# A change to a kernel

A Trainium2 kernel in Tile. Each change is traced through the code before it is run; then its result is given, and at the end why.

## The inputs

From the reference program:

~~~python
D_MODEL = 1024
BATCH = 1
SEQ = 2048
DEPTH = 2
N_MIXERS = 4
BLOCK_Q = 128
LN_EPS = 1e-5
RMS_EPS = 1e-6
DN_ALPHA = (2 * DEPTH) ** 0.25
DN_BETA = (8 * DEPTH) ** -0.25
ROPE_THETA = 500000.0
ROPE_FRACTION = 4
FOX_HEADS = 8
FOX_HEAD_DIM = D_MODEL // FOX_HEADS
DSA_HEADS = 8
DSA_HEAD_DIM = D_MODEL // DSA_HEADS
DSA_ROPE_DIM = DSA_HEAD_DIM // ROPE_FRACTION
DSA_NOPE_DIM = DSA_HEAD_DIM - DSA_ROPE_DIM
DSA_KV_RANK = 128
IDX_HEADS = 8
IDX_DIM = 64
IDX_ROPE_DIM = IDX_DIM // ROPE_FRACTION
TOPK_MAX = 256
RWKV_HEAD_DIM = 64
RWKV_HEADS = D_MODEL // RWKV_HEAD_DIM
RWKV_DECAY_LORA = 64
RWKV_AAA_LORA = 64
RWKV_GN_EPS = 64e-5
RET_HEADS = 4
RET_HEAD_DIM = D_MODEL // RET_HEADS
RET_CHUNK = 128
RET_THETA = 10000.0
kernel_name = 'hybrid_fox_dsa_rwkv7_retnet_trunk'
_drawn_inputs = setup_inputs
def setup_inputs(seed: int = 0) -> dict:
    key = jax.random.key(seed)
    keys = iter(jax.random.split(key, 40))
    D = D_MODEL
    f32 = jnp.float32
    def nrm(shape, scale):
        return jax.random.normal(next(keys), shape, f32) * scale
    def unif(shape, lo, hi):
        return jax.random.uniform(next(keys), shape, f32, lo, hi)
    w_s = D ** -0.5
    o_s = D ** -0.5 * DN_BETA
    fox_width = 3 * FOX_HEADS * FOX_HEAD_DIM + FOX_HEADS + D
    dsa_width = (DSA_HEADS * DSA_HEAD_DIM + DSA_KV_RANK + DSA_ROPE_DIM
                 + IDX_HEADS * IDX_DIM + IDX_DIM + IDX_HEADS + D)
    return {
        'x': nrm((BATCH, SEQ, D), 1.0),
        'ln_g': 1.0 + nrm((DEPTH, D), 0.02),
        'ln_b': nrm((DEPTH, D), 0.02),
        'fox_w_in': nrm((D, fox_width), w_s),
        'fox_b_f': unif((FOX_HEADS,), 1.0, 5.0),
        'fox_w_out': nrm((D, D), o_s),
        'dsa_w_in': nrm((D, dsa_width), w_s),
        'dsa_kv_norm_g': 1.0 + nrm((DSA_KV_RANK,), 0.02),
        'dsa_w_uk': nrm((DSA_HEADS, DSA_KV_RANK, DSA_NOPE_DIM), DSA_KV_RANK ** -0.5),
        'dsa_w_uv': nrm((DSA_HEADS, DSA_KV_RANK, DSA_HEAD_DIM), DSA_KV_RANK ** -0.5),
        'dsa_w_out': nrm((D, D), o_s),
        'rwkv_mu': unif((6, D), 0.0, 1.0),
        'rwkv_w_in': nrm((D, 4 * D), w_s),
        'rwkv_w0': unif((D,), -6.0, -1.0),
        'rwkv_w_lora_a': nrm((D, RWKV_DECAY_LORA), w_s),
        'rwkv_w_lora_b': nrm((RWKV_DECAY_LORA, D), 0.5 * RWKV_DECAY_LORA ** -0.5),
        'rwkv_a0': nrm((D,), 0.5),
        'rwkv_a_lora_a': nrm((D, RWKV_AAA_LORA), w_s),
        'rwkv_a_lora_b': nrm((RWKV_AAA_LORA, D), 0.5 * RWKV_AAA_LORA ** -0.5),
        'rwkv_k_k': 0.85 + nrm((D,), 0.05),
        'rwkv_k_a': 1.0 + nrm((D,), 0.05),
        'rwkv_r_k': nrm((RWKV_HEADS, RWKV_HEAD_DIM), 0.1),
        'rwkv_gn_g': 1.0 + nrm((D,), 0.02),
        'rwkv_gn_b': nrm((D,), 0.02),
        'rwkv_w_out': nrm((D, D), o_s),
        'ret_w_in': nrm((D, 4 * D), w_s),
        'ret_gn_g': 1.0 + nrm((D,), 0.02),
        'ret_w_out': nrm((D, D), o_s),
    }
def setup_inputs(seed=0):
    import zlib
    import numpy as np
    out = dict(_drawn_inputs(seed))
    spreads = {}
    factors = {'dsa_kv_norm_g': 8.0}
    for name, (base, spread) in spreads.items():
        noise = np.random.default_rng([zlib.crc32(name.encode()), seed]).standard_normal(out[name].shape)
        drawn = base * np.exp(spread * noise) if base else spread * noise
        out[name] = jnp.asarray(drawn.astype(out[name].dtype))
    for name, factor in factors.items():
        out[name] = (out[name] * factor).astype(out[name].dtype)
    return out
~~~

## The kernel

This version passes the check below. Parts that the changes do not touch are left out, as marked.

~~~python
from contextlib import ExitStack, contextmanager
from functools import partial
from itertools import islice
from statistics import NormalDist
import numpy as np
import concourse.bass as bass
import concourse.tile as tile
from concourse import mybir
F32 = mybir.dt.float32
R = mybir.dt.float32r
BF = mybir.dt.bfloat16
I32 = mybir.dt.int32
F16 = mybir.dt.float16
OP = mybir.AluOpType
AF = mybir.ActivationFunctionType
AX = mybir.AxisListType
# ... lines 17 to 20 left out
NT = S // 128
# ... lines 22 to 30 left out
LN_EPS = 1e-5
RMS_EPS = 1e-6
NEG = -1e30
MARK = -float(2 ** 101)
NITER = 9
SHIFT = 14.0
TCA = {"schedule_with_timeline_sim": True}
GROUPS = ((7, 6, 5, 4, 3, 2), (11, 10, 9, 8), (15, 14, 13, 12))
CUTS = ((3, False, False), (1, True, False), (2, True, True))
# ... lines 40 to 46 stand in the diff
        "M": 2432, "pad1": 3200, "pad2": 896, "pad3": 4096, "P": 4096, "A": 4096, "X": 4096}
TURNED = ("PT", "PU", "PX")
PS_BUFS = {"S": 3, "T": 2, "U": 2, "O": 1}
UTAGS = "SUSUS"
QTAGS = "SSU"
CTAGS = "TTO"
YT = "SO", "SU"
ORD = ((2, 3, 1, 0), (1, 0, 3, 2))
HOLD = 36
BACK = 2
MERGE = 2
JOBS = 3
FIRSTK = (("QS", 1024), ("QS", 1024)), (("RW", 512), ("RW", 512), ("K", 1024))
ROOMS = ((("QS", (4, 5, 3)), ("QS", (6, 7)), ("W", (2, 1, 10))),
         (("M", (8, 9)), ("W", (12,)), ("W", (13,)), ("W", (14,)), ("W", (15,)), ("W", (11,))))
SUMS = "acdcbad"
FTAGS = "STUSTUS"
SCAN = 2
# ... lines 65 to 73 left out
PACE = 2, 3
MID = (5, 6, 7)
FST = (1, 0)
def _angles(rot):
# ... lines 78 to 80 left out
    return np.cos(ang).T.astype(np.float32), np.sin(ang).T.astype(np.float32)
# ... lines 82 to 115 left out
def lay_out(inp):
# ... lines 117 to 120 left out
    fw = a["fox_w_in"]
# ... lines 122 to 124 left out
    o["fw"] = mtiles(np.concatenate([fw[:, 0:2048], fw[:, 3080:4104], fw[:, 2048:3072]], 1))
# ... lines 126 to 128 left out
    dw = a["dsa_w_in"]
    q, ckv, kr, qi, ki, wi, gate = np.split(dw, np.cumsum([1024, 128, 32, 512, 64, 8]), axis=1)
# ... lines 131 to 141 left out
    o["dw"] = mtiles(np.concatenate([t0, t1, t2, ckv] + qr + [qn, gate], 1))
# ... lines 143 to 150 left out
def trunk(tc, A, out, taps=None):
    nc = tc.nc
    with ExitStack() as ctx:
        K = Trunk(ctx, tc, A, out)
# ... lines 155 to 158 left out
        with K.phase(0):
            K.load_wo(0)
            K.load_ln(0)
            first, second, rest = K.dsa_jobs()
# ... lines 163 to 180 left out
    for job in jobs:
# ... lines 182 to 185 left out
    for k, (jobs, lo, hi) in enumerate(((main, 0.0, 1.0), (side, start, end))):
        total, done = sum(c for c, _ in jobs), 0.0
        for i, (c, job) in enumerate(jobs):
# ... lines 189 to 191 left out
class Trunk:
    def __init__(self, ctx, tc, A, out):
        self.tc, self.nc, self.A, self.out = tc, tc.nc, A, out
        nc = self.nc
        self.sb = ctx.enter_context(tc.tile_pool(name="sb", bufs=1))
        self.ps = ctx.enter_context(tc.tile_pool(name="ps", bufs=1, space=bass.MemoryType.PSUM))
# ... lines 198 to 200 left out
        for name, shape in (("q1", q), ("k1", k), ("v1", v), ("q2", q), ("kn", [768, 2, S]), ("kr", [32, 2, S]),
                            ("v2", v)):
            self.scr[name] = tc.dram_tile(shape, F16, name="scr_" + name)
        for name, shape in (("cum", [H, S]), ("rel", [H, S]), ("g1", t), ("og1", t), ("g2", t), ("og2", t),
                            ("x1", [S, 1024]), ("xh", [2, 4, 128, 1024]),
                            ("xl", [2, 4, 128, 1024]), ("qis", t), ("kis", [128, S]), ("lath", [128, S]),
                            ("latl", [128, S])):
# ... lines 208 to 210 left out
        self.zt = self.sb.tile([128, 4, len(sum(GROUPS, ()))], F32, name="ztab")
        marks = self.sb.tile([128, 3], F32, name="marks")
        self.mark, self.ones, self.kvg = (marks[:, i:i + 1] for i in range(3))
        self.scales = self.sb.tile([128, 18], F32, name="scales")
# ... lines 215 to 222 left out
        self.most = self.zt.rearrange("p a b -> p (a b)")
        self.powers = self.sb.tile([128, 2, 18], F32, name="powers")
        self.wi = self.flog
        self.acc_i = self.unit_i = 0
        self.turn = self.scoring = False
        self.later = []
    def constants(self):
        nc, A = self.nc, self.A
# ... lines 231 to 234 left out
    def t(self, tag, shape, dt=F32):
        self.uid += 1
        pool, bufs = (self.pool, self.bufs) if tag in self.bufs else (self.sb, BUFS)
        return pool.tile(shape, dt, name=f"{tag}_{self.uid}", tag=tag, bufs=bufs[tag])
# ... lines 239 to 247 left out
    def e(self, shape, dt=F32):
        return self.t("E", shape, dt)
# ... lines 250 to 256 left out
    def ps_tile(self, tag):
        self.uid += 1
        return self.ps.tile([128, 512], F32, name=f"{tag}_{self.uid}", tag=tag, bufs=PS_BUFS[tag])
# ... lines 260 to 264 left out
    def unit(self):
        self.unit_i += 1
        return self.psum(UTAGS[self.unit_i % len(UTAGS)])
    def mm3(self, o, lh, ll, rh, rl, start, stop):
        mm = self.nc.tensor.matmul
        first = mm(o, lh, rh, start=start, stop=False, skip_group_check=True)
        mm(o, lh, rl, start=False, stop=False, skip_group_check=True)
        mm(o, ll, rh, start=False, stop=stop, skip_group_check=True)
        return first
    def sub(self, eng, o, a, b):
        eng.tensor_tensor(out=o, in0=a, in1=b, op=OP.subtract)
    def split(self, hi, lo, src, eng=None):
        self.nc.scalar.activation(hi, src, AF.Copy)
        self.sub(eng or self.nc.gpsimd, lo, src, hi)
    def weights(self, src):
        hi, lo = self.t("W", [128, 8, 128], R), self.t("W", [128, 8, 128], R)
        for s in (0, 4):
            raw = self.t("RW", [128, 4, 128])
            self.nc.sync.dma_start(raw.rearrange("p k c -> p (k c)"), src[:, s * 128:s * 128 + 512])
            self.split(hi[:, s:s + 4], lo[:, s:s + 4], raw)
        return hi, lo
    def proj(self, w, X, chunks, evac):
        wh, wl = w
        for ch in chunks:
            ps = self.acc()
            for kt in range(8):
                xh, xl = X[kt // 4, ch]
                op = self.mm3(ps, wh[:, kt], wl[:, kt], xh[:, kt % 4], xl[:, kt % 4], kt == 0, kt == 7)
                if kt == 0:
                    self.lead = op
            evac(ps, ch)
    def to_dram(self, name, row0, func=AF.Copy, scale=1.0):
        def evac(ps, ch):
            o = self.e([128, 512])
            self.nc.scalar.activation(o, ps, func, scale=scale)
            self.nc.sync.dma_start(self.scr[name][row0:row0 + 128, ch * 512:(ch + 1) * 512], o)
        return evac
    def planes(self, out, src, scale):
        nc = self.nc
        nc.scalar.activation(out[0], src, AF.Copy, scale=scale)
        nc.vector.scalar_tensor_tensor(out[1], src, scale, out[0], op0=OP.mult, op1=OP.subtract)
    def pair(self, tag="E"):
        t = self.t(tag, [128, 2, 512], F16)
        return t, (t[:, 0], t[:, 1])
    def largest(self, out, src):
        return self.nc.vector.tensor_reduce(out, src, axis=AX.X, op=OP.max, apply_absolute_value=True)
    def across(self, cols, out, tag="O"):
        nc, V = self.nc, self.nc.vector
        n = cols.shape[-1]
        ps = self.ps_tile(tag)
        turn = nc.tensor.transpose(ps[:n, :128], cols, self.ident)
        if self.lead:
            self.follow(turn, self.lead, "no product waits for sizes")
        top = self.tiny(1)
        V.tensor_reduce(top[:n], ps[:n, :128], axis=AX.X, op=OP.max)
        nc.tensor.matmul(ps[:, 128:128 + n], top[:n, :1].to_broadcast([n, 128]), self.ident[:n, :n],
                         start=True, stop=True)
        V.tensor_scalar(out, ps[:, 128:128 + n], 1e-15, None, op0=OP.max)
    def power(self, i, n):
        V = self.nc.vector
        s, inv = (self.powers[:, x, i:i + n] for x in range(2))
        V.tensor_scalar(inv.bitcast(I32), inv.bitcast(I32), 0x7f800000, None, op0=OP.bitwise_and)
# ... lines 327 to 361 stand in the diff
        cut(1, a22)
        self.sub(P, a21, a11, a21)
        cut(2, a21)
        self.sub(P, a11, a22, a11)
        self.sub(P, a22, a12, a11)
        cut(3, a22)
        cut(4, a11)
        cut(5, a12)
        if m == 24:
            ff = self.e([128, 2, 4, 8])
            nc.sync.dma_start(ff.rearrange("p a k c -> p (a k c)"), self.A["ff"])
            nc.scalar.activation(ff, ff, AF.Copy, scale=s)
            for i, half in ((0, 0), (1, 0), (3, 1), (5, 1)):
                self.split(blocks[i][:, 0, :, 128:], blocks[i][:, 1, :, 128:], ff[:, half])
        return blocks
# ... lines 377 to 400 stand in the diff
                self.sub(V, b11, b12, b11)
            elif i == 2:
                self.sub(V, b12, b22, b12)
            elif i == 4:
# ... lines 405 to 437 stand in the diff
        for i in range(7):
            name = SUMS[i]
            new = name not in sums
            if new:
                sums[name] = self.ps_tile(FTAGS[self.acc_i % 7])[:, :n]
                self.acc_i += 1
# ... lines 444 to 450 stand in the diff
                    if tiles:
                        js, to = slice(j * 128, (j + 1) * 128), ps[:, a * wd:a * wd + more]
                        op = self.mm3(to, xh[:, k, js], xl[:, k, js], wh[:, k, :more], wl[:, k, :more], start, stop)
                    else:
                        op = self.mm3(ps, wh[:, k], wl[:, k], xh[:, k], xl[:, k], start, stop)
                    if a == k == 0:
                        self.lead = op
                    elif new and k == 0:
                        self.follow(op, self.lead, "the first clears the bank")
# ... lines 460 to 465 left out
            elif i == 4:
                V.tensor_tensor(out=main(u), in0=main(ps), in1=main(u), op=OP.add)
                z = self.e([128, 512])[:, :n]
                V.tensor_tensor(out=main(z), in0=main(sums["d"]), in1=main(u), op=OP.add)
                y = self.e([128, 512])[:, :n]
                V.tensor_tensor(out=y, in0=sums["c"], in1=u, op=OP.add)
                nc.gpsimd.tensor_tensor(out=main(z), in0=main(z), in1=main(v), op=OP.add)
                evac(y, 0, 1)
            elif i == 5:
                evac(ps, 0, 0)
                evac(z, 1, 1)
            elif i == 6:
                V.tensor_tensor(out=main(u), in0=main(ps), in1=main(u), op=OP.add)
                evac(u, 1, 0)
            yield
    def fox_proj(self):
        nc, A, V = self.nc, self.A, self.nc.vector
# ... lines 483 to 496 stand in the diff
                nc.scalar.activation(o, src, AF.Silu, scale=f)
                nc.sync.dma_start(self.scr["g1"][row + 128 * i:row + 128 * i + 128,
                                                 (2 * p + c) * 512:(2 * p + c + 1) * 512], o)
            def side(src, i, c):
                t, parts = self.pair("SC")
                self.planes(parts, src, f)
                r, ch = row + 128 * i, 2 * p + c
                to = self.scr["q1"][ch, r:r + 128] if out == "cq" else \
                    self.scr["k1"][r:r + 128, :, ch * 512:(ch + 1) * 512]
                nc.sync.dma_start(to, t)
            if out == "v":
                def value(tiles, src, i, c):
                    n, o = len(tiles), 8 * p + 4 * c + tiles[0]
                    t = self.t("SC", [128, n, 2, 128], F16)
                    src = src.rearrange("p (j d) -> p j d", j=n)
                    self.planes((t[:, :, 0], t[:, :, 1]), src[:, :, :128], f)
                    nc.sync.dma_start(self.scr["v1"][m % 8 + i][:, o:o + n], t)
                    if m == 24 and i == 0:
                        V.tensor_scalar(self.flog[:, o:o + n], src[:, :, 128:], f2, None, op0=OP.mult)
                if m == 24:
                    f2 = self.tiny(1, "tz")
                    V.tensor_tensor(out=f2, in0=winv, in1=xinv, op=OP.mult)
# ... lines 519 to 640 stand in the diff
                                           (lg, wq2, rt * DH ** -0.5), (lg, wt, rt), (g, wuv, 128.0))):
                V.tensor_tensor(out=z[:, i:i + 1], in0=u, in1=v, op=OP.mult)
                V.tensor_scalar(z[:, i:i + 1], z[:, i:i + 1], f, None, op0=OP.mult)
# ... lines 644 to 664 stand in the diff
        nc.sync.dma_start(bf, self.A["fb"].to_broadcast([128, 8]))
        W = NT * 8
        scratch = self.t("QS", [128, 1024])
        z, e, t, u, p, ls, off, onesm = (scratch[:, i * W:(i + 1) * W] for i in range(8))
        off = off.rearrange("p (a b) -> p a b", b=8)
        nc.vector.tensor_tensor(out=z.rearrange("p (a b) -> p a b", b=8), in0=self.flog,
                                in1=bf[:, None, :].to_broadcast([128, NT, 8]), op=OP.add)
        nc.scalar.activation(e, z, AF.Abs)
        nc.scalar.activation(e, e, AF.Exp, scale=-1.0)
        nc.vector.tensor_scalar(u, e, 2.0, None, op0=OP.add)
        nc.vector.reciprocal(u, u)
# ... lines 676 to 687 left out
        nc.sync.dma_start(tri, self.A["tri"])
        nc.tensor.matmul(c1[:, :W], tri, ls, start=True, stop=True)
        nc.tensor.matmul(c2[:, :W], onesm, ls, start=True, stop=True)
# ... lines 691 to 693 left out
        nc.vector.tensor_tensor(out=z.rearrange("p (b a) -> p a b", b=8),
                                in0=c1[:, :W].rearrange("p (a b) -> p a b", b=8), in1=off, op=OP.add)
        tp = self.acc()
        nc.tensor.transpose(tp[:, :W], z, self.ident)
        row = self.e([128, W])
        nc.vector.tensor_copy(row, tp[:, :W])
        nc.sync.dma_start(self.scr["cum"].rearrange("h (a p) -> (h a) p", p=128), row)
# ... lines 701 to 704 left out
        nc.vector.tensor_scalar(rel, row, -1.0, ref, op0=OP.mult, op1=OP.add)
        nc.vector.tensor_scalar(rel, rel, self.scale("both", 0), None, op0=OP.mult)
        nc.sync.dma_start(self.scr["rel"].rearrange("h (a p) -> (h a) p", p=128), rel)
    def attention(self, layer):
        self.turns, self.turnq, self.half_i = [], [], 1
        self.sums = self.t("N", [128, NCH, 32])
# ... lines 711 to 718 left out
        kv, jobs = self.load_kv(layer, 0)
        soon = ORD[layer][0] // 2 + 1
        nxt = self.load_chunk(layer, *seq[0])
        for job in jobs[:soon]:
            job()
        jobs, per = jobs[2:2 + soon] + jobs[soon:2] + jobs[2 + soon:], 1
        wait, due = [], 0
        for n, (h, c) in enumerate(seq):
# ... lines 727 to 731 left out
            if n % NCH == 1 and h + 1 < H:
                kv, jobs = self.load_kv(layer, h + 1)
                per = -(-len(jobs) // (JOBS * (NCH - 1)))
            for half in range(2):
                late, turned = len(wait), 0
                pieces = sum(len(self.cuts((4 * c + 2 * half + i + 1) * 128, 512)) for i in range(2))
                for i, j in enumerate((2 * half, 2 * half + 1)):
# ... lines 739 to 749 left out
                    if n % NCH or n == 0:
                        for job in jobs[:per]:
                            job()
                        jobs = jobs[per:]
# ... lines 754 to 759 left out
            self.gate(cs)
# ... lines 761 to 764 left out
    def load_masks(self, rooms):
        for tag, tiles in rooms:
            room, o = self.t(tag, [128, S + 384 if tag == "M" else S], BF), 0
            for t in tiles:
# ... lines 769 to 774 left out
                else:
                    load = self.nc.sync.dma_start(m, self.scr["mask"][t][:, :n])
                    if self.turns:
                        self.follow(load, self.turns[-1], "what comes first is loaded first")
    def load_kv(self, layer, h):
        nc = self.nc
        st = {"layer": layer}
        rooms = FIRSTK[layer] if h == 0 else (("K", 1024), ("K", 1024))
        st["k"] = []
        def key(s):
            while sum(n for _, n in rooms[:len(st["k"])]) < s + 1024:
                tag, n = rooms[len(st["k"])]
                a = sum(n for _, n in rooms[:len(st["k"])])
                to = self.t(tag, [128, 2, n], F16)
# ... lines 789 to 792 left out
                st["k"].append(to)
                for b in range(a, a + n, 512):
                    st[b] = to[:, :, b - a:b - a + 512]
        def value(s):
            if s == 0:
                st["v"] = self.t("V", [128, NT, 2, 128], F16)
            t = s // 128
            v = self.scr["v2" if layer else "v1"][h]
            (nc.sync if h else nc.scalar).dma_start(st["v"][:, t:t + 8], v[:, t:t + 8])
        return st, [partial(f, s) for f in (key, value) for s in range(0, S, 1024)]
# ... lines 803 to 809 stand in the diff
            return cs
        if self.rel[0] != h:
            self.rel = h, [self.t("W", [128, 1024]) for _ in range(2)]
            for a, t in enumerate(self.rel[1]):
                nc.sync.dma_start(t, self.scr["rel"][h:h + 1, a * 1024:a * 1024 + 1024].to_broadcast([128, 1024]))
        cs["rel"] = self.rel[1]
        return cs
    def gate(self, cs):
        nc = self.nc
        layer, h, c = cs["layer"], cs["h"], cs["c"]
        g = cs["gate"] = self.e([128, 512])
        nc.sync.dma_start(g, self.scr["g2" if layer else "g1"][h * 128:(h + 1) * 128, c * 512:(c + 1) * 512])
        r = self.tiny(4)
        nc.vector.tensor_scalar(r, cs["l"], self.scale("v", layer), None, op0=OP.mult)
        nc.vector.reciprocal(r, r)
        ps = self.ps_tile("T")
# ... lines 826 to 828 left out
    def qk_tile(self, cs, j, i):
# ... lines 830 to 834 left out
        if at == 0:
            cs["row"] = self.t("PR", [128, S])
            if c < MERGE or i:
                cs["pair"] = self.t("PP", [128, 2 * S], F16)
        off = 2 * i * (n - 128) if c < MERGE else 0
        row = cs["row"][:, at:at + n]
        pair = cs["pair"][:, off:off + 2 * n] if c < MERGE or i else None
        mn = None
        for a, b in self.cuts(n, 512):
# ... lines 844 to 848 left out
            self.mm3(sc[:, :w], qh, ql, kh, kl, True, True)
# ... lines 850 to 852 left out
            for lo, bias in self.biases(cs, qt, a, b):
                hi = lo + bias.shape[-1]
                m2 = self.tiny(1)
                nc.vector.tensor_tensor_reduce(out=row[:, lo:hi], in0=sc[:, lo - a:hi - a], in1=bias,
                                               op0=OP.add, op1=OP.min, scale=-1.0, scalar=3e38 if mn is None else mn,
# ... lines 858 to 869 left out
        nc.scalar.activation(row, row, AF.Exp, bias=up, scale=neg, accum_out=cs["l"][:, j:j + 1])
# ... lines 871 to 875 left out
        hi, lo = (pair.rearrange("p (k a q) -> p a k q", a=2, q=128)[:, x] for x in range(2))
        row = row.rearrange("p (k q) -> p k q", q=128)
# ... lines 878 to 886 left out
        ps = self.ps_tile("T")[:, :(b - a) * 128]
        for k in range(a, b):
            nc.tensor.transpose(ps[:, (k - a) * 128:(k - a + 1) * 128], row[:, k * 128:(k + 1) * 128], self.ident)
        ps = ps.rearrange("p (k q) -> p k q", q=128)
        hi, lo = (turned[:, 2 * a + x:2 * b:2] for x in range(2))
        nc.scalar.activation(hi, ps, AF.Copy)
        self.sub(nc.vector, lo, ps, hi)
    def cuts(self, n, least=256):
        ends = [0, *range(512, n, 512), n]
# ... lines 896 to 903 left out
    def pv_tile(self, part, kt):
        nc = self.nc
        cs, half = part["cs"], part["half"]
        c, last = cs["c"], 4 * cs["c"] + 2 * half + 1
        first = part is cs["halves"][0]
# ... lines 909 to 911 left out
        to = cs["O"][:, half * 256 + o:half * 256 + 256].rearrange("p (i q) -> p i q", q=128)
        hi, lo = (part["T"][:, 2 * kt + x + (2 * last if o else 0)::2 * last][:, :1 if o else 2] for x in range(2))
# ... lines 914 to 928 left out
    def load_wo(self, layer):
        name = "do" if layer else "fo"
        self.early = {}
        def early(n):
            for i in [4 * ORD[layer][0] + j for j in range(OGE)][len(self.early):n]:
                self.early[i] = self.load_og(layer, i)
        self.wo = []
        rooms = [self.t("P", [128, 2, 1024], R) for _ in range(8)]
        for g in range(4):
            early(OGS[layer][g])
            hi, lo = (rooms[i] for i in WOP[layer][g])
            for k in range(2):
                for s in (0, 512):
                    raw = self.t("RW" if s else "E", [128, 512])
# ... lines 943 to 946 left out
    def load_og(self, layer, i):
        nc = self.nc
        og = self.scr["og2" if layer else "og1"].rearrange("(k p) t -> p k t", p=128)
        hi, lo = self.t("W", [128, 8, 128], R), self.t("W", [128, 8, 128], R)
        for k in (0, 4):
            raw = self.t("RW", [128, 4, 128])
# ... lines 953 to 955 left out
    def out_proj(self, layer, ahead=()):
# ... lines 957 to 961 left out
        for n, i in enumerate(4 * c + j for c in ORD[layer] for j in range(4)):
# ... lines 963 to 969 left out
            for kt in range(8):
                wh, wl = self.wo[kt // 2]
# ... lines 972 to 984 left out
            for s in range(2):
# ... lines 986 to 997 left out
                if i < 8:
                    o = (i % 4) * 128
                    xh, xl = (t[:, :, o:o + 128] for t in self.X1[s, i // 4])
                else:
                    if s == 0:
                        st = self.t("P", [128, 4, 512], R)
                    xh, xl = (st[:, :, (2 * s + k) * 128:(2 * s + k + 1) * 128] for k in range(2))
# ... lines 1005 to 1017 left out
    def follow(self, op, lead, reason):
        self.tc.add_manual_dep(op.ins, lead.ins.name,
                               mybir.DependencyInfo(mybir.DependencyClass.NoSync, mybir.DependencyReason.DATA),
                               reason=reason)
# ... lines 1022 to 1054 left out
    def spread(self, name, row, src, ch):
        self.store(self.scr[name].rearrange("(h r) t -> h r t", h=8)[:, row:row + src.shape[0] // 8,
                                                                     ch * 512:(ch + 1) * 512], src)
    def dsa_jobs(self):
        nc, A = self.nc, self.A
        def keys(ps, ch, tabs):
# ... lines 1061 to 1064 left out
            kp, parts = self.pair()
# ... lines 1066 to 1087 left out
        def qi_rest(m):
            def evac(ps, ch):
                hi, lo = self.e([128, 512], R), self.e([128, 512], R)
                nc.scalar.activation(hi, ps, AF.Copy)
                self.sub(nc.vector, lo, ps, hi)
                self.spread("qis", 16 + 16 * m, hi.bitcast(F32), ch)
                self.spread("qis", 80 + 16 * m, lo.bitcast(F32), ch)
            return evac
        def q_rope(g):
            def evac(ps, ch, tabs):
                ro = self.rope(ps, *tabs)
                t, parts = self.pair()
                self.planes(parts, ro, self.scale("q", 1))
                q2 = self.scr["q2"][ch].rearrange("(h r) a t -> h r a t", h=8)
                for x in range(2):
                    self.store(q2[4 * g:4 * g + 4, 16 * x:16 * x + 16], t[64 * x:64 * x + 64])
            return evac
        def q_rest(m):
            def evac(ps, ch):
                t, parts = self.pair()
                self.planes(parts, ps, self.scale("cq", 1))
                q2 = self.scr["q2"][ch].rearrange("(h r) a t -> h r a t", h=8)
                self.store(q2[:, 32 + 16 * m:48 + 16 * m], t)
            return evac
        u, lat = [], {}
        def up():
            hi, lo = self.t("P", [128, 1792], R), self.t("P", [128, 1792], R)
            for a in range(0, 1792, 448):
                raw = self.t("RW", [128, 448])
# ... lines 1117 to 1119 left out
        def latent(ps, ch):
# ... lines 1121 to 1129 left out
            def scale(rs):
                b = self.psum("T")
                for j in range(4):
                    nc.tensor.transpose(b[:, j * 128:(j + 1) * 128], rs[:, j:j + 1].to_broadcast([128, 128]),
                                        self.ident)
                nc.vector.scalar_tensor_tensor(ck, ck, self.kvg, b, op0=OP.mult, op1=OP.mult)
                hi, lo = self.e([128, 512], R), self.e([128, 512], R)
                self.split(hi, lo, ck, nc.vector)
                self.put("lath", 0, hi.bitcast(F32), ch)
                self.put("latl", 0, lo.bitcast(F32), ch)
# ... lines 1140 to 1146 left out
        def up_key(ch, m):
            uh, ul = u
            p = self.unit()
            cols = slice(m * 128, (m + 1) * 128)
            self.mm3(p, uh[:, cols], ul[:, cols], *at(ch), True, True)
            t, parts = self.pair()
            self.planes(parts, p, self.scale("k", 1))
            nc.sync.dma_start(self.scr["kn"][m * 128:(m + 1) * 128, :, ch * 512:(ch + 1) * 512], t)
        def up_value(ch, j, s):
# ... lines 1156 to 1158 left out
            cols = slice(768 + s * 512, 768 + (s + 1) * 512)
# ... lines 1160 to 1165 left out
        evac = [keys, qi_rope] + [qi_rest(m) for m in range(3)] + [latent] + [q_rope(g) for g in range(2)]
        evac += [q_rest(m) for m in range(6)] + [self.to_dram("g2", m * 128, AF.Silu) for m in range(8)]
        W = {}
        def load(m):
            W[m] = self.weights(A["dw"][m])
        def tile(m, ch):
            names = {0: ("kcs",), 1: ("qic", "qisn"), 6: ("qc", "qs"), 7: ("qc", "qs")}.get(m)
            out = partial(evac[m], tabs=self.angles(names, ch)) if names else evac[m]
            jobs, self.later = self.later, []
            self.proj(W[m], self.X1, (ch,), out)
            for job in jobs:
                job()
# ... lines 1178 to 1180 left out
        def jobs(order):
            out, kept = [], []
            for m, ch in order:
                if m not in kept:
                    kept = kept[-2:] + [m]
                    out.append((0.0, partial(load, m)))
                else:
                    kept = [x for x in kept if x != m] + [m]
                out.append((5.2, partial(tile, m, ch)))
            return out
        def over(tiles, *chunks):
            return [(m, ch) for ch in chunks for m in tiles]
        first = jobs(over((0, 1, 2), *FST) + over((3, 4), *FST))
        at_start = [j for j in first if j[0] == 0.0][:3]
        first = at_start + [j for j in first if j not in at_start]
        second = [jobs(o) for o in (over((3, 4, 5), 2) + over((0, 1, 2), 2), over(MID, 0, 1),
# ... lines 1197 to 1204 left out
        first = paced(first, 2, PACE[0])
        second = second[0] + paced(second[1], 3, PACE[1]) + second[2]
        ups = [(0.0, partial(at, 0))]
        for ch in range(NCH):
# ... lines 1209 to 1212 left out
        G = ((17, 18, 19), (20, 21))
# ... lines 1214 to 1237 left out
        groups = [self.select(t, st) for t in GROUPS]
        jobs = list(groups[0][0])
        for k, (_, search) in enumerate(groups):
# ... lines 1241 to 1248 left out
        load = nc.sync.dma_start(qs.bitcast(F32), self.scr["qis"].rearrange("(h p) t -> p h t", p=128)
                                 [:, :, qt * 128:(qt + 1) * 128])
# ... lines 1251 to 1264 left out
    def select(self, tiles, st):
        nc, V = self.nc, self.nc.vector
        G = len(tiles)
# ... lines 1268 to 1271 left out
        mean, var, T, f, e, _, cnt, Tn, full = (sv[:, i] for i in range(9))
        ends, moved, sides = sv[:, 9:13], sv[:, 2:4], (sv[:, 13:15], sv[:, 15:17])
        mv = sv[:, 15:17].rearrange("p a b -> p (a b)").rearrange("p (g c) -> p g c", c=2)
        g0 = sum(GROUPS, ()).index(tiles[0])
        zt, dens, base, mid = (self.zt[:, i, g0:g0 + G] for i in range(4))
        room = []
        cut, on_dve, whole = CUTS[GROUPS.index(tiles)]
# ... lines 1279 to 1418 left out
    A = {k: nc.dram_tensor("in_" + k, a.shape, mybir.dt.from_np(a.dtype), kind="ExternalInput").ap()
         for k, a in arrays.items()}
# ... lines 1421 to 1431 left out
~~~

## The check

Each version is built for the chip and then run in the instruction-level simulator with its race detector on. The run must end, and the outputs must be finite and agree with the reference within bounds. A version can fail by a data race, a semaphore race, a deadlock, NaN or inf, wrong values, a read of memory that it has not written, or a refusal by the build. The simulator fills memory that was never written with NaN and refuses most reads of bytes that still belong to an earlier tile. Tile gives a tile its slot at its first write; tiles of one tag take their slots in the order in which the code first writes them, while other ready work may be reordered; a deadlock over slots is found when the kernel is built.

## Change 1, to the kernel above

~~~diff
--- before.py
+++ after.py
@@ -40,7 +40,7 @@
 BUFS = {"W": 6, "E": 8, "RW": 3, "QS": 2, "SC": 3, "ty": 9, "tz": 4, "tb": 2, "mb": 2}
 PHASE = ({"KV": 8, "P": 10}, {"K": 4, "V": 2, "PT": 1, "PU": 1, "PX": 1, "PR": 4, "PP": 3, "I": 1, "N": 3},
          {"K": 4, "V": 2, "PT": 1, "PU": 1, "PX": 1, "PR": 4, "PP": 3, "M": 1, "N": 3}, {"P": 8},
-         {"A": 4, "X": 14})
+         {"A": 3, "X": 15})
 ORDER = ((), ("N", "I", "PR", "PT", "pad1", "PU", "K", "PP", "V", "PX"),
          ("N", "M", "PX", "PT", "PU", "pad2", "PR", "K", "V", "PP"), ("pad3", "P"), ("A", "X"))
 SIZE = {"K": 2048, "V": 4096, "PT": 8192, "PU": 8192, "PX": 8192, "PR": 4096, "PP": 4096, "I": 128, "N": 256,
@@ -327,35 +327,32 @@
         V.tensor_scalar(inv, inv, 2.0 ** -12, None, op0=OP.mult)
         V.reciprocal(s, inv)
     def power_of(self, m):
-        return {16: 1, 18: 2, 20: 4, 22: 5}.get(m, 6 + (m if m < 16 else m - 8) // 2)
+        return 2 + (m - 24) // 2 if m >= 24 else 6 + m // 2
     def fox_raw(self, m):
         raw = self.t("A", [128, 4, 512])
         for i in range(2):
             self.nc.sync.dma_start(raw[:, 2 * i:2 * i + 2].rearrange("p a c -> p (a c)"), self.A["fw"][m + i])
         return raw
-    def fox_weights(self, m, raw=None, plain=False):
+    def fox_weights(self, m):
         nc, P = self.nc, self.nc.gpsimd
-        raw = raw or self.fox_raw(m)
+        raw = self.fox_raw(m)
         flat = raw.rearrange("p a c -> p (a c)")
         i = self.power_of(m)
         s = self.powers[:, 0, i:i + 1]
         nc.scalar.activation(flat, flat, AF.Copy, scale=s)
-        w, n = (136, 3) if m == 24 else (128, 2)
-        if n == 3:
-            rooms = [self.t("A", [128, 3, 2, 4 * w], F16) for _ in range(3)]
-        else:
-            rooms = [self.t("W", [128, 2, 2, 4 * w], F16) for _ in range(2 if plain else 3)]
-            if not plain:
-                rooms.append(self.t("RW", [128, 1, 2, 4 * w], F16))
-        blocks = [rooms[i // n][:, i % n].rearrange("p a (k c) -> p a k c", c=w) for i in range(4 if plain else 7)]
+        rooms = {}
+        for i, where in enumerate((0, 1, 2, 3, 2, 4, 5) if m == 24 else (0, 0, 1, 1, 2, 2, 3)):
+            rooms.setdefault(where, []).append(i)
+        blocks = [None] * 7
+        for x in rooms.values():
+            w = 136 if m == 24 and x[0] in (0, 1, 3, 5) else 128
+            t = self.t("RW" if x == [6] else "W", [128, len(x), 2, 4 * w], F16)
+            for n, i in enumerate(x):
+                blocks[i] = t[:, n].rearrange("p a (k c) -> p a k c", c=w)
         def cut(i, src):
             hi, lo = (blocks[i][:, x, :, :128] for x in range(2))
             self.split(hi, lo, src.rearrange("p (k c) -> p k c", c=128))
         a11, a12, a21, a22 = (raw[:, i] for i in range(4))
-        if plain:
-            for i, src in enumerate((a11, a21, a12, a22)):
-                cut(i, src)
-            return blocks
         cut(0, a11)
         cut(6, a22)
         P.tensor_tensor(out=a22, in0=a21, in1=a22, op=OP.add)
@@ -377,24 +374,15 @@
     def fox_tokens(self, p):
         nc, V, A = self.nc, self.nc.vector, self.A
         xv = A["xT"].rearrange("(g k p) t -> g p k t", k=4, p=128)[:, :, :, p * 1024:p * 1024 + 1024]
-        cols, raws, blocks = self.most[:, 6:14], [], []
-        s = self.powers[:, 0, 3 * p:3 * p + 1]
+        raws, blocks = {}, []
+        s = self.powers[:, 0, p:p + 1]
         self.X[p] = blocks
         def load(k):
-            raw = self.t("A" if p else "X", [128, 4, 512])
+            raws[k] = self.t("A", [128, 4, 512])
             for g in range(2):
-                nc.sync.dma_start(raw[:, 2 * g:2 * g + 2], xv[g][:, k].rearrange("p (c t) -> p c t", c=2))
-            raws.append(raw)
-        def size(g, k):
-            if p:
-                src = self.t("QS", [128, 1024])
-                nc.sync.dma_start(src, xv[g][:, k])
-            else:
-                src = raws[k][:, 2 * g:2 * g + 2].rearrange("p c t -> p (c t)")
-            self.largest(cols[:, 4 * g + k:4 * g + k + 1], src)
+                nc.sync.dma_start(raws[k][:, 2 * g:2 * g + 2], xv[g][:, k].rearrange("p (c t) -> p c t", c=2))
         def rooms():
-            V.tensor_reduce(self.most[:, 3 * p:3 * p + 1], cols, axis=AX.X, op=OP.max)
-            blocks.extend(self.t("X", [128, 2, 4, 512], F16) for _ in range(7 if p else 8))
+            blocks.extend(self.t("X", [128, 2, 4, 512], F16) for _ in range(7))
         def make(i, k):
             b11, b12, b21, b22 = (raws[k][:, x] for x in range(4))
             if i == 1:
@@ -405,33 +393,15 @@
                 self.sub(V, b22, b22, b11)
             elif i == 6:
                 self.sub(V, b21, b21, b22)
-            src = (b11, b11, b12, b22, b22, b21, b21, b12)[i]
+            src = (b11, b11, b12, b22, b22, b21, b21)[i]
             hi, lo = blocks[i][:, 0, k], blocks[i][:, 1, k]
             nc.scalar.activation(hi, src, AF.Copy, scale=s)
             V.scalar_tensor_tensor(lo, src, s, hi, op0=OP.mult, op1=OP.subtract)
-        return load, size, rooms, make
-    def fox_plain(self, w, p, evac):
-        sums = []
-        for n, i in enumerate((0, 7, 5, 3)):
-            if n < 2:
-                for t in range(2):
-                    sums.append(self.ps_tile("SSTUSTUO"[self.acc_i]))
-                    self.acc_i += 1
-            for t in range(2):
-                ps = sums[2 * (n % 2) + t]
-                wh, wl = (w[t + 2 * (n // 2)][:, x] for x in range(2))
-                xh, xl = (self.X[p][i][:, x] for x in range(2))
-                for k in range(4):
-                    op = self.mm3(ps, wh[:, k], wl[:, k], xh[:, k], xl[:, k], n < 2 and k == 0, k == 3)
-                    if k == 0:
-                        self.lead = op
-                if n > 1:
-                    evac(ps, t, n - 2)
-            yield
+        return load, rooms, make
     def fox_unit(self, w, p, evac, tiles=None):
         nc, V = self.nc, self.nc.vector
         X, sums = self.X[p], {}
-        wd = w[0].shape[-1]
+        wd = max(b.shape[-1] for b in w)
         n = len(tiles) * wd if tiles else 512
         def main(t):
             return t.rearrange("p (j c) -> p j c", c=wd)[:, :, :128] if wd > 128 else t
@@ -444,7 +414,7 @@
             ps = sums[name]
             wh, wl = (w[i][:, x] for x in range(2))
             xh, xl = (X[i][:, x] for x in range(2))
-            more = wd if i in (0, 1, 3, 5) else 128
+            more = w[i].shape[-1]
             for a, j in enumerate(tiles or (0,)):
                 for k in range(4):
                     start, stop = new and a == k == 0, k == 3
@@ -483,14 +453,14 @@
         self.X, self.lead = {}, None
         nc.sync.dma_start(self.ident, A["ident"])
         powers = self.powers
-        def unit(m, p, w, plain=False):
+        def unit(m, p, w):
             f = self.tiny(1, "tz")
             out = ("cq", "k", None, "v")[m // 8]
-            winv, xinv = (powers[:, 1, i:i + 1] for i in (self.power_of(m), 3 * p))
+            winv, xinv = (powers[:, 1, i:i + 1] for i in (self.power_of(m), p))
             if out is None:
                 V.tensor_tensor(out=f, in0=winv, in1=xinv, op=OP.mult)
             else:
-                V.scalar_tensor_tensor(f, winv, xinv, self.scale(out, 0), op0=OP.mult, op1=OP.mult)
+                V.scalar_tensor_tensor(f, winv, xinv, self.scales[:, 15:16] if out == "v" else self.scale(out, 0), op0=OP.mult, op1=OP.mult)
             row = m % 8 * 128
             def gate(src, i, c):
                 o = self.t("SC", [128, 512])
@@ -519,122 +489,140 @@
                 for tiles in ((0, 1), (2, 3)) if m == 24 else ((0, 1, 2, 3),):
                     yield from self.fox_unit(w, p, partial(value, tiles), tiles)
             else:
-                yield from (self.fox_plain if plain else self.fox_unit)(w, p, side if out else gate)
+                yield from self.fox_unit(w, p, side if out else gate)
         def all_of(*units):
             for _ in zip(*units):
                 pass
-        load, size, rooms, make = self.fox_tokens(0)
-        sizes = (16, 18), (20, 22)
-        raws = {16: self.fox_raw(16)}
-        for k in range(4):
-            load(k)
-        raws[18] = self.fox_raw(18)
-        self.largest(self.most[:, 1:2], raws[16].rearrange("p a c -> p (a c)"))
-        for k in range(4):
+        def tile(m, chunks):
+            self.proj(W[m], X, chunks, self.to_dram("g1", m % 8 * 128, AF.Silu))
+        X, W = {}, {}
+        xv = A["xT"].rearrange("(g k p) t -> g p k t", k=4, p=128)
+        first = (16, 17, 18)
+        for ch in range(2):
             for g in range(2):
-                size(g, k)
-        self.largest(self.most[:, 2:3], raws[18].rearrange("p a c -> p (a c)"))
+                hi, lo = self.t("X", [128, 4, 512], R), self.t("X", [128, 4, 512], R)
+                for k in range(4):
+                    if ch == 0 and (g, k) in ((0, 0), (0, 2), (1, 0)):
+                        m = first[len(W)]
+                        W[m] = self.weights(A["fw"][m])
+                    raw = self.e([128, 512])
+                    nc.sync.dma_start(raw, xv[g][:, k, ch * 512:(ch + 1) * 512])
+                    self.split(hi[:, k], lo[:, k], raw, V)
+                    i = 2 + 8 * ch + 4 * g + k
+                    self.largest(self.most[:, i:i + 1], raw)
+                X[g, ch] = hi, lo
+        for ch in range(2):
+            for m in first:
+                tile(m, (ch,))
+        V.tensor_reduce(self.most[:, 0:1], self.most[:, 2:18], axis=AX.X, op=OP.max)
+        self.across(self.most[:, :1], powers[:, 1, :1])
+        self.power(0, 1)
+        load, rooms, make = self.fox_tokens(0)
+        load1, rooms1, make1 = self.fox_tokens(1)
+        early, late, find, spread = self.bounds()
         rooms()
-        self.across(self.most[:, :3], powers[:, 1, :3])
-        self.power(0, 3)
-        W = [self.fox_weights(m, raws[m], True) for m in (16, 18)]
-        units = [unit(m, 0, w, True) for m, w in zip((16, 18), W)]
-        load1, size1, rooms1, make1 = self.fox_tokens(1)
-        for n, i in enumerate((0, 7, 5, 3)):
-            for k in range(4):
-                make(i, k)
-            if n == 3:
-                for m in (20, 22):
-                    raws[m] = self.fox_raw(m)
-                    self.largest(self.most[:, self.power_of(m)][:, None], raws[m].rearrange("p a c -> p (a c)"))
-                for k in range(4):
-                    for g in range(2):
-                        size1(g, k)
-                rooms1()
-            for u in units:
-                next(u)
-            if n == 3:
-                self.across(self.most[:, 3:6], powers[:, 1, 3:6], "T")
-                self.power(3, 3)
-        all_of(*units)
-        self.acc_i = 0
-        for i in (1, 2, 4, 6):
-            for k in range(4):
-                make(i, k)
-        for m in (20, 22):
-            u = unit(m, 0, self.fox_weights(m, raws[m]))
-            for k in (0, 1) if m == 20 else (2, 3):
-                load1(k)
+        for n, m in enumerate((19, 20, 21, 22, 23)):
+            W[m] = self.weights(A["fw"][m])
+            if n < 4:
+                load(n)
+            for job in islice(early, 6):
+                job()
+            if n < 4:
                 for i in range(7):
-                    make1(i, k)
-                    if k % 2 == 0:
-                        next(u)
-            all_of(u)
+                    make(i, n)
+            if n == 4:
+                for job in early:
+                    job()
+            tile(m, (0, 1))
+        w = self.fox_weights(24)
+        rooms1()
         self.constants()
-        scan, find, spread = self.bounds()
-        w = self.fox_weights(16)
-        for n, m in enumerate((16, 18, 20, 22)):
-            u = unit(m, 1, w)
-            if n < 3:
-                w = self.fox_weights(m + 2)
-            for _ in u:
-                if n < 3:
-                    for job in islice(scan, SCAN):
+        order = [(m, 0) for m in (24, 26, 28, 30)] + [(m, 1) for m in (24, 26, 28, 30, 16, 18, 20, 22)]
+        order += [(m, None) for m in (0, 8, 2, 4, 6, 10, 12, 14)]
+        for n, (m, p) in enumerate(order):
+            if p is None:
+                all_of(unit(m, 0, w))
+            if n + 1 < len(order):
+                later = self.fox_weights(order[n + 1][0])
+            if n < 4:
+                load1(n)
+            for i, _ in enumerate(unit(m, p or (p is None) * 1, w)):
+                if n < 4 and i < 7:
+                    make1(i, n)
+                if 4 <= n < 7:
+                    for job in islice(late, SCAN):
                         job()
-            if n == 2:
-                for job in scan:
+            if n == 6:
+                for job in late:
                     job()
                 find()
-        spread()
-        self.power(6, 12)
-        nc.sync.dma_start(self.zt, A["ztab"].rearrange("p (a b) -> p a b", a=4))
-        order = (24, 0, 8, 26, 28, 30, 2, 4, 6, 10, 12, 14)
-        w = self.fox_weights(24)
-        for n, m in enumerate(order):
-            for p in range(2):
-                all_of(unit(m, p, w))
-                if p == 0 and n + 1 < len(order):
-                    later = self.fox_weights(order[n + 1])
+                spread()
+                self.power(6, 12)
+                nc.sync.dma_start(self.zt, A["ztab"].rearrange("p (a b) -> p a b", a=4))
+            if n == 8:
+                self.fox_gates()
             w = later
-            if m == 24:
-                self.fox_gates()
     def scale(self, name, layer):
         i = ("q", "k", "v").index(name) if name in "qkv" else 6 + 2 * ("cq", "both", "per", "neg").index(name)
         i = 3 * layer + i if i < 6 and name in "qkv" else i + layer
         return self.scales[:, i:i + 1]
     def bounds(self):
         nc, A, V = self.nc, self.A, self.nc.vector
-        most = self.most
-        used = [14]
-        def largest(src):
-            i, used[0] = used[0], used[0] + 1
-            self.follow(self.largest(most[:, i:i + 1], src), self.lead, "what the start needs comes first")
-        def load(ap):
+        most, fw, dw, uk = self.most, A["fw"], A["dw"], A["ukv"]
+        xv = A["xT"].rearrange("(g k p) t -> g p k t", k=4, p=128)[:, :, :, 1024:]
+        def load(i, ap):
             n = ap.shape[-1]
             raw = self.t("QS" if n > 512 else "SC", [128, n])
             self.follow(nc.sync.dma_start(raw, ap), self.lead, "what the start needs comes first")
-            largest(raw)
-        fw, dw, uk = A["fw"], A["dw"], A["ukv"]
-        groups = [[partial(load, fw[m]) for m in range(a, a + 8)] for a in (0, 8, 24)]
-        groups += [[partial(load, dw[m]) for m in range(6, 14)], [partial(load, dw[0])]]
-        groups += [[partial(load, uk[:, :768])], [partial(load, uk[:, 768:])], [partial(largest, self.kvg)]]
-        groups += [[partial(load, A[n][0:1].rearrange("o (p c) -> (o p) c", p=128))] for n in ("lng", "lnb")]
-        groups += [[partial(load, A["ff"])]]
-        m = len(groups)
-        col = self.t("mb", [128, m + 12])
-        b = self.t("mb", [128, m + 12])
+            op = self.largest(most[:, i:i + 1], raw)
+            self.follow(op, self.lead, "what the start needs comes first")
+        def row(name):
+            return A[name][0:1].rearrange("o (p c) -> (o p) c", p=128)
+        first = [(2 + 4 * g + k, xv[g][:, k]) for g in range(2) for k in range(4)]
+        first += [(18 + m, fw[24 + m]) for m in range(8)] + [(26, A["ff"])]
+        others = [dw[m] for m in range(6, 14)] + [dw[0], uk[:, :768], uk[:, 768:], row("lng"), row("lnb"), self.kvg]
+        second = [(27 + m, fw[m]) for m in range(24)] + [(2 + i, ap) for i, ap in enumerate(others)]
+        b = self.t("mb", [128, 7])
+        z = self.scales
+        def scale(cols):
+            V.tensor_scalar(cols, cols, 1e-15, None, op0=OP.max)
+            V.tensor_scalar(cols.bitcast(I32), cols.bitcast(I32), 0x7f800000, None, op0=OP.bitwise_and)
+            V.reciprocal(cols, cols)
+            V.tensor_scalar(cols, cols, 2.0 ** 14, None, op0=OP.mult)
+        def early():
+            for x in first:
+                yield partial(load, *x)
+            yield values
+        def values():
+            col = self.t("mb", [128, 7])
+            V.tensor_reduce(most[:, 1:2], most[:, 2:10], axis=AX.X, op=OP.max)
+            V.tensor_copy(col[:, :1], most[:, 1:2])
+            V.tensor_reduce(col[:, 1:5], most[:, 18:26].rearrange("p (a b) -> p a b", b=2), axis=AX.X, op=OP.max)
+            V.tensor_tensor(out=col[:, 1:2], in0=col[:, 1:2], in1=most[:, 26:27], op=OP.max)
+            V.tensor_reduce(col[:, 5:6], most[:, 0:2], axis=AX.X, op=OP.max)
+            V.tensor_reduce(col[:, 6:7], most[:, 18:26], axis=AX.X, op=OP.max)
+            self.across(col, b)
+            V.tensor_copy(self.powers[:, 1, 1:6], b[:, :5])
+            self.power(1, 5)
+            V.tensor_copy(z[:, 16:17], b[:, 5:6])
+            V.tensor_copy(z[:, 17:18], b[:, 6:7])
+            V.tensor_tensor(out=z[:, 15:16], in0=z[:, 16:17], in1=z[:, 17:18], op=OP.mult)
+            V.tensor_scalar(z[:, 15:16], z[:, 15:16], 1024.0, None, op0=OP.mult)
+            scale(z[:, 15:16])
+        def late():
+            for x in second:
+                yield partial(load, *x)
         def find():
-            for i, a in enumerate(ends[:-1]):
-                V.tensor_reduce(col[:, 1 + i:2 + i], most[:, ends[i - 1] if i else 14:a], axis=AX.X, op=OP.max)
-            V.tensor_reduce(col[:, :1], most[:, 0:4:3], axis=AX.X, op=OP.max)
-            V.tensor_reduce(col[:, m:], most[:, 14:38].rearrange("p (a b) -> p a b", b=2), axis=AX.X, op=OP.max)
-            V.tensor_tensor(out=col[:, m + 8:m + 9], in0=col[:, m + 8:m + 9], in1=most[:, used[0] - 1:used[0]],
-                            op=OP.max)
+            col = self.last = self.t("mb", [128, 21])
+            for i, (a, n) in enumerate(((27, 8), (35, 8), (2, 8), (10, 1), (11, 1), (12, 1), (15, 1), (13, 1), (14, 1))):
+                V.tensor_reduce(col[:, i:i + 1], most[:, a:a + n], axis=AX.X, op=OP.max)
+            V.tensor_reduce(col[:, 9:], most[:, 27:51].rearrange("p (a b) -> p a b", b=2), axis=AX.X, op=OP.max)
         def spread():
-            self.across(col, b)
-            V.tensor_copy(self.powers[:, 1, 6:], b[:, m:])
-            x, wq, wk, wv, wq2, wt, wuk, wuv, g, lg, lb = (b[:, i:i + 1] for i in range(m))
-            z = self.scales
+            b = self.t("mb", [128, 21])
+            self.across(self.last, b)
+            V.tensor_copy(self.powers[:, 1, 6:], b[:, 9:])
+            wq, wk, wq2, wt, wuk, wuv, g, lg, lb = (b[:, i:i + 1] for i in range(9))
+            x, wv = z[:, 16:17], z[:, 17:18]
             V.tensor_tensor(out=lg, in0=lg, in1=lb, op=OP.add)
             rt = 2.0 ** 0.5 * 1024.0
             for i, (u, v, f) in enumerate(((x, wq, 1024.0 * DH ** -0.5), (x, wk, 1024.0), (x, wv, 1024.0),
@@ -644,21 +632,12 @@
             V.tensor_tensor(out=wuk, in0=g, in1=wuk, op=OP.mult)
             V.tensor_scalar(wuk, wuk, 128.0, None, op0=OP.mult)
             V.tensor_tensor(out=z[:, 4:5], in0=z[:, 4:5], in1=wuk, op=OP.max)
-            z6 = z[:, :6]
-            V.tensor_scalar(z6, z6, 1e-15, None, op0=OP.max)
-            V.tensor_scalar(z6.bitcast(I32), z6.bitcast(I32), 0x7f800000, None, op0=OP.bitwise_and)
-            V.reciprocal(z6, z6)
-            V.tensor_scalar(z6, z6, 2.0 ** 14, None, op0=OP.mult)
+            scale(z[:, :6])
             V.tensor_scalar(z[:, 6:8], z[:, 0:6:3], DH ** -0.5, None, op0=OP.mult)
             V.tensor_tensor(out=z[:, 8:10], in0=z[:, 0:6:3], in1=z[:, 1:6:3], op=OP.mult)
             V.reciprocal(z[:, 10:12], z[:, 8:10])
             V.tensor_scalar(z[:, 12:14], z[:, 10:12], -1.0, None, op0=OP.mult)
-        def jobs():
-            for g in groups:
-                yield from g
-                ends.append(used[0])
-        ends = []
-        return jobs(), find, spread
+        return early(), late(), find, spread
     def fox_gates(self):
         nc = self.nc
         bf = self.tiny(8)
@@ -803,7 +782,7 @@
     def load_chunk(self, layer, h, c):
         nc = self.nc
         cs = {"layer": layer, "h": h, "c": c, "l": self.sums[:, c, 4 * h:4 * h + 4], "halves": []}
-        q, parts = self.pair("SC" if (h, c) == (0, ORD[layer][0]) else "E")
+        q, parts = self.pair(("SC" if layer else "RW") if (h, c) == (0, ORD[layer][0]) else "E")
         nc.sync.dma_start(q, self.scr["q2" if layer else "q1"][c, h * 128:(h + 1) * 128])
         cs["q"] = parts
         if layer:
~~~

### Trace

1. Hunks in order.
 - `PHASE`: tag A goes from 4 slots to 3, tag X from 14 to 15.
 - `power_of` is renumbered. `fox_weights` loses `plain`/`raw` and puts blocks in W and RW only, including m=24.
 - `fox_tokens` loses `size` and block 7, and uses A for both halves. `fox_plain` goes.
 - `fox_unit`: `wd` becomes the maximum width, `more` the block width.
 - `unit`: token power index `p`, and `scales[:, 15:16]` for v.
 - The `fox_proj` main flow is rewritten: gates for chunks 0 and 1 go through `proj`, then an `order` list.
 - `bounds` is split into early, late, find and spread, with new `most` columns, mb tiles of 7 and 21, and scales 15 to 17.
 - `load_chunk`: layer 0's first q moves from SC to RW.

2. Slot sizes. An A tile `[128, 4, 512]` F32 is 8192 bytes. An X tile is 8192 bytes both as `[128, 4, 512] R` and as `[128, 2, 4, 512] F16`. A plus X stays at 18 equal slots. In W, `[128, 2, 2, 512]` F16 is 4096 bytes and `[128, 1, 2, 544]` is 2176, against 4096 for `[128, 8, 128]` R. In RW, `[128, 1, 2, 512]` F16 is 2048, the size of `[128, 4, 128]` F32, and so is the q pair. No slot grows.

3. `power_of` and its columns. m=24, 26, 28, 30 give 2 to 5; m=0..14 give 6 to 13; m=16..22 give 14 to 17. `powers` has 18 columns. In `values`, `col[:, 1:5]` holds the pair maxima of `most[:, 18:26]`, with ff (column 26) merged into the m=24 pair. `b[:, :5]` goes to powers 1..5: index 1 is the second token half, 2..5 the v weights. In `find`, `col[:, 9:]` takes 12 pairs from 27..50 and lands in powers 6..17. Every index agrees.

4. `most` is `zt` flattened: 4 × 14 = 56 columns. The first token scan writes 2 + 8ch + 4g + k, at most 17; `first` writes 2..9, 18..25 and 26; `second` writes 27..50 and 2..15. Does reuse of 2..9 destroy anything? Program order is reduce 2:18 into column 0, then `first` writes, then `values` reduces 2:10 into column 1, then `second` writes. Tile orders these accesses. The table DMA into `zt` is written after `find` has copied everything to `self.last`. Nothing is lost.

5. Does `others` match `find`? dw 6..13 take 2..9, dw[0] takes 10, the two uk parts 11 and 12, lng 13, lnb 14, kvg 15. `find` reads (27,8), (35,8), (2,8), 10, 11, 12, 15, 13, 14 into wq, wk, wq2, wt, wuk, wuv, g, lg, lb. The names in `spread` have that order. kvg is now copied SBUF to SBUF into a `[128, 1]` SC tile, which DMA may do. The name `constants` and the earlier use of kvg point to the load; its body is left out. `late` runs after `self.constants()`.

6. Early jobs: 8 + 9 + `values` = 18, taken six at a time at n=0, 1, 2. So `values` is traced at n=2, before `fox_weights(24)` and `make1`, the first readers of powers 1..5. `power(0, 1)` precedes `make(0, 0)`. Late jobs: 24 + 14 = 38; unit (24, 1) yields 14 times and consumes 28, unit (26, 1) takes the other 10. `find`, `spread` and `power(6, 12)` come at n=6; the first weights needing them, m=16, are made at n=7. No unwritten power is read.

7. Scales. v units read `scales[:, 15:16]`, formed from x·wv·1024 through `scale`. Attention reads column 2, formed in `spread` from columns 16 and 17 with the same factor and rounding to a power of two. They agree bit for bit. `scale("neg", 1)` is column 13, so 15..17 are not otherwise named in the printed code.

8. Direct gates. `W[m]` is hi/lo `[128, 8, 128]`, and `proj` indexes `X[kt // 4, ch]` at `kt % 4`, matching the split of `xT` by g and k. m=16..18 run in both chunks, 19..23 in the loop: all eight gate tiles for tokens 0..1023. The pairs 16, 18, 20, 22 with p=1 write columns 1024 and up. g1 is complete, each element once. `p or (p is None) * 1` gives 0, 1 and, for None, 1 after the p=0 unit has run.

9. X slots: eight R tiles plus seven blocks for p=0 make 15. `rooms1` blocks are first written in `make1(0, 0)`, after the code of `tile(23, …)`, the last reader of the eight. Seven plus seven then live together. `make` runs i = 0..6 in order for each k, so the in-place sums go as p=1 did before. Raws at `load(n)` are one A slot each.

10. W under m=24 is the sharp question. `where` (0, 1, 2, 3, 2, 4, 5) gives five W tiles and one RW tile. `fox_weights(26)` needs three more W before the code of `unit(24, 0)`: eight against six slots. Is this a cycle? The first W of m=26 gets slot six; the other two wait for releases by matmuls of `unit(24, 0)`. That unit writes PSUM, tz, SC and E tiles and reads X[0]; it first-writes no W, A or RW tile. So it can be scheduled while m=26's cuts wait. The blocked prefetch holds raw(26) in A; `load1(0)` takes another A slot, and raw(24) is freed once its cuts are done. `make1` needs only A and X.
 At n=3, m=24 is prefetched behind m=30: five against three free. Its `ff` E tile takes one of eight and waits for the blocks, while `unit(30, 0)` still finds E room. Prefetch of 26 at n=4 repeats the first case. The wait is finite.

11. Widths for m=24: blocks 0, 1, 3, 5 get 136 columns, the pair [2, 4] and [6] get 128. `more` therefore equals the old test's values, and `wd` stays 136. The ff split writes columns 128: of blocks 0, 1, 3, 5 only.

12. mb: col(7), b(7), last(21), b(21) in first-write order with two slots. The third waits for the last read of the first, and the fourth for the copies out of the second, all earlier in code. No cycle. `follow` edges all point to an already traced instruction, so none runs forward. RW for the first q: fox blocks have had their last readers traced by then, and three slots suffice on the printed lines; one of `load_chunk`'s two callers is left out.

13. Weighing. No fault was found. Riskiest are the new W tiles in `fox_weights(24)` next to the prefetch of 26; what closes this is that `unit(m, p or (p is None) * 1, w)` needs no W slot to progress. Unseen bodies of `constants` and `acc` leave some doubt. The forecast is that the version should pass, with a slot deadlock as the main alternative.

Verdict before the run: it passes the check (chance of passing: 80 in 100).

### Result

The version passed the check. It also gave the right result on a Trainium2 chip.

## Why change 1 passed

A near version read memory that it had not written, or went out of bounds:

~~~text
RuntimeError: Attempt to read data for sbuf tensor scales_87 (id: 9) accessed memory that's uninitialized
~~~

From that version to this one:

~~~diff
--- before.py
+++ after.py
@@ -560,5 +560,5 @@
                 self.power(6, 12)
                 nc.sync.dma_start(self.zt, A["ztab"].rearrange("p (a b) -> p a b", a=4))
-            if n == 4:
+            if n == 8:
                 self.fox_gates()
             w = later
~~~

The easiest place to break is the new position of `fox_gates`. It has two needs.

The first is `self.flog`, filled by `unit(24, 0)` at n=0 and `unit(24, 1)` at n=4. After n=4 that need is met.

The second is `V`-engine input from the scales: `nc.vector.tensor_scalar(rel, rel, self.scale("both", 0), None, op0=OP.mult)`. By `scale`, that is column 6 + 2·1 + 0 = 8. Among the printed lines only `spread` writes it: `V.tensor_tensor(out=z[:, 8:10], ...)`, called in the `if n == 6:` block.

The near version called `fox_gates` under `if n == 4:`, so the read was traced before any write, and Tile has no earlier write to order it after. The message names an uninitialized read of `scales_87`. It prints no instruction, so column 8 is the likely site, and the one differing line points there. `if n == 8:` puts the call after `spread`. In the kernel before the change, `spread()` stood before the loop that called `fox_gates`. The rule that a read must follow a write comes from the code order and the message.

The trace in hindsight. The forecast was right, but the riskiest access was not found.

Steps 6 and 7 come nearest. Step 6 orders `spread` and the powers, and step 7 checks column 2 and columns 13 and 15 to 17. Neither checks column 8, which `fox_gates` reads. No step opens the call at `if n == 8:`, so step 13 names the W tiles instead.

The recounts hold: 56 columns of `most`, 18 early jobs, 38 late jobs taken as 28 and 10, 15 X slots, and eight W tiles against six.

The run settles the W, X and mb slot doubts of steps 9, 10 and 12, and the left-out bodies of `constants` and `acc` and the left-out caller of `load_chunk`.

To carry over. When a change moves both a routine that forms scale columns and a routine that reads them inside one unrolled loop, list every column the reader takes, by evaluated index, and check that its writer is called before it, at an earlier trip or above it in the same trip; one satisfied input, such as `flog`, is not enough.
